# A change to a kernel

A Trainium2 kernel in Tile. Each change is traced through the code before it is run; then its result is given, and at the end why.

## The inputs

From the reference program:

~~~python
D_MODEL = 1024
BATCH = 1
SEQ = 2048
DEPTH = 1
DEC_BATCH = 8
DEC_SEQ = 4
PAST_LEN = 16384
PAGE_SIZE = 128
D_MIX = D_MODEL
W_A = D_MIX // 2
W_B = D_MIX - W_A
H_A = 8
HD_A = W_A // H_A
CONV_W = 4
LRU_C = 8.0
S5_GROUP = 16
G_B = W_B // S5_GROUP
N_S5 = 64
D_FF = 4 * D_MODEL
ALPHA = (2.0 * DEPTH) ** 0.25
BETA = (8.0 * DEPTH) ** -0.25
LN_EPS = 1e-5
kernel_name = "hymba_rglru_s5_deepnorm_adaln_step"
~~~

The reference program's inputs, by name, type and shape:

~~~text
x_prompt: float32 [1, 2048, 1024]
x_sample: float32 [8, 4, 1024]
state_conv: float32 [1, 8, 3, 512]
state_rglru_h: float32 [1, 8, 512]
state_s5_re: float32 [1, 8, 32, 64]
state_s5_im: float32 [1, 8, 32, 64]
c_prompt: float32 [1, 1024]
c_sample: float32 [8, 1024]
ada_w: float32 [1, 1024, 6144]
ada_b: float32 [1, 6144]
in_proj: float32 [1, 1024, 1536]
conv_w: float32 [1, 4, 512]
conv_b: float32 [1, 512]
rg_wr: float32 [1, 8, 64, 64]
rg_br: float32 [1, 8, 64]
rg_wi: float32 [1, 8, 64, 64]
rg_bi: float32 [1, 8, 64]
rg_lam: float32 [1, 512]
s5_a_re: float32 [1, 32, 64]
s5_a_im: float32 [1, 32, 64]
s5_log_dt: float32 [1, 32]
s5_b_re: float32 [1, 32, 64, 16]
s5_b_im: float32 [1, 32, 64, 16]
s5_c_re: float32 [1, 32, 16, 64]
s5_c_im: float32 [1, 32, 16, 64]
s5_d: float32 [1, 32, 16]
glu_w: float32 [1, 512, 512]
glu_b: float32 [1, 512]
out_proj: float32 [1, 1024, 1024]
ln1_g: float32 [1, 1024]
ln1_b: float32 [1, 1024]
mlp_w1: float32 [1, 1024, 4096]
mlp_b1: float32 [1, 4096]
mlp_w2: float32 [1, 4096, 1024]
mlp_b2: float32 [1, 1024]
ln2_g: float32 [1, 1024]
ln2_b: float32 [1, 1024]
~~~

## The kernel

This version passes the check below. Parts that the changes do not touch are left out, as marked.

~~~python
import math
from contextlib import ExitStack
import concourse.bass as bass
import concourse.tile as tile
from concourse import mybir
from concourse.masks import make_identity
from concourse._compat import with_exitstack
F32 = mybir.dt.float32
F32R = mybir.dt.float32r
I32 = mybir.dt.int32
AF = mybir.ActivationFunctionType
ALU = mybir.AluOpType
PSUM = bass.MemoryType.PSUM
DRAM = bass.MemoryType.DRAM
P = 128
D = 1024
KD = D // P
TP = 2048
NS, JS = 8, 4
TS = NS * JS
T = TP + TS
FF = 4096
G, NST, KC = 32, 64, 16
L = 8
NCH = TP // L
NC2 = NCH + 2 * NS
ALPHA = 2.0 ** 0.25
EPS = 1e-5
MAGIC = 12582912.0
@with_exitstack
def trunk(ctx: ExitStack, tc: tile.TileContext, *args):
    nc = tc.nc
    a = dict(zip(_INS, args[: len(_INS)]))
    outs = args[len(_INS):]
    (o_yp, o_ys, o_cp, o_hp, o_srp, o_sip, o_cs, o_hs, o_srs, o_sis) = outs
    V, S, Q, PE, SP = nc.vector, nc.scalar, nc.gpsimd, nc.tensor, nc.sync
    def tt(eng, out, in0, in1, op):
        return eng.tensor_tensor(out=out, in0=in0, in1=in1, op=op)
    def mul(eng, out, x, y):
        return tt(eng, out, x, y, ALU.mult)
    def add(eng, out, x, y):
        return tt(eng, out, x, y, ALU.add)
    def sub(eng, out, x, y):
        return tt(eng, out, x, y, ALU.subtract)
    def ts(eng, out, in0, s1, s2=None, op0=ALU.mult, op1=ALU.add):
        if s2 is None:
            eng.tensor_scalar(out, in0, s1, None, op0)
        else:
            eng.tensor_scalar(out, in0, s1, s2, op0, op1)
    def stt(out, in0, s, in1, op0=ALU.mult, op1=ALU.add):
        return V.scalar_tensor_tensor(out, in0, s, in1, op0, op1)
    def act(out, in_, f, **kw):
        return S.activation(out, in_, f, **kw).ins
    def f32(ap):
        return ap.bitcast(F32)
    def after_all(firsts, thens):
        for x in thens:
            for y in firsts:
                tc.add_manual_dep(x, y.name, mybir.DependencyInfo(mybir.DependencyClass.NoSync,
                                                                  mybir.DependencyReason.DATA), reason="table order")
    def split(hi, lo, src, eng):
        act(hi, src, AF.Copy)
        return sub(eng, lo, src, f32(hi))
    cst = ctx.enter_context(tc.tile_pool(name="cst", bufs=1))
    dr = ctx.enter_context(tc.tile_pool(name="dr", bufs=1, space=DRAM))
    def ctile(shape, nm, dt=F32):
        return cst.tile(shape, dt, tag=nm, name=nm)
    def dtile(shape, nm):
        return dr.tile(shape, F32, tag=nm, name=nm)
    Hd = dtile([KD, P, T], "Hd")
    Ud = dtile([4, L, P, NC2], "Ud")
    Yd = dtile([4, L, P, NC2], "Yd")
    Gd = dtile([4, P, T], "Gd")
    Xd = dtile([4, P, T], "Xd")
    Nd = dtile([KD, P, T], "Nd")
    Od = {g: dtile([4, 4, P, 704], f"Od{g}") for g in (1, 2)}
    Cd = dtile([2, 2, KD, P, 348], "Cd")
    BCd = dtile([4, P, 2, 8, P], "BCd")
    Td = dtile([240, 512], "Td")
    ident = ctile([P, P], "ident")
    make_identity(nc, ident)
    rowsA = [("ada_b", 48)]
    rowsB = [("mlp_b1", 32), ("conv_w", 16), ("conv_b", 4), ("rg_br", 4), ("rg_bi", 4), ("rg_lam", 4), ("glu_b", 4),
             ("mlp_b2", 8), ("ln1_g", 8), ("ln1_b", 8)]
    vec = {}
    mods = ctile([P, 48, 9], "mods")
    sc1p = ctile([P, KD, 9], "sc1p")
    cT = ctile([P, KD, 32], "cT")
    V.memset(cT, 0.0)
    sel = ctile([P, 2, 9], "sel")
    for n in range(2):
        add(V, sel[:, n, :], ident[:, 64 * n:64 * n + 9], ident[:, 64 * n + 32:64 * n + 41])
    ada_w = a["ada_w"][0]
    SH1, SC1, G1, SH2, SC2, G2 = [mods[:, 8 * i:8 * i + 8, :] for i in range(6)]
    xp = a["x_prompt"][0]
    xs = a["x_sample"].rearrange("s j d -> (s j) d")
    inw = a["in_proj"][0]
    xst = {}
    def rpool(name, bufs=1):
        return tc.tile_pool(name=name, bufs=bufs, side="right", reuse_waits="tile")
    def lpool(name, bufs=1):
        return tc.tile_pool(name=name, bufs=bufs, reuse_waits="tile")
    def bank(name, bufs=1):
        return tc.tile_pool(name=name, bufs=bufs, space=PSUM, reuse_waits="tile")
    psum = ctx.enter_context(bank("ps"))
    def ptile(shape, tag, nm):
        return psum.tile(shape, F32, tag=tag, name=nm, bufs=2)
    rp = ctx.enter_context(lpool("rp"))
    def raw_tile(nm):
        return rp.tile([P, D], F32, tag="raw", name=nm, bufs=3)
    stage = [raw_tile]
    last_pair = [None]
    wpa = ctx.enter_context(lpool("wpa"))
    wpb_cm = lpool("wpb")
    wpb = wpb_cm.__enter__()
    def wslot(nm, which, pool, bufs=5):
        return pool.tile([P, D], F32R, tag="w" + which, name=which + nm, bufs=bufs)
    def wpair(nm, src, eng, pool, view=None, scale=None, after_ins=None, hi_on_v=False):
        raw = stage[0]("r" + nm)
        with tc.issue_after(after_ins) if after_ins is not None else ExitStack():
            last_pair[0] = SP.dma_start(raw if view is None else view(raw), src).ins
        wh, wl = wslot(nm, "h", pool), wslot(nm, "l", pool)
        if scale is None:
            if hi_on_v:
                V.tensor_copy(wh, raw)
                sub(eng, wl, raw, f32(wh))
            else:
                split(wh, wl, raw, eng)
        else:
            ts(V, wh, raw, scale)
            stt(wl, raw, scale, f32(wh), ALU.mult, ALU.subtract)
        return wh, wl
    def by_k(t):
        return t.rearrange("p (k c) -> p k c", k=KD)
    def ada_load(sec, k, t):
        last_pair[0] = SP.dma_start(t, ada_w[k * P:(k + 1) * P, sec * D:(sec + 1) * D]).ins
        return t
    def ada_mm(pa, k, ws):
        for e, w in enumerate(ws):
            for n in range(2):
                q = 64 * n + 32 * e
                PE.matmul(pa[q:q + 32, :], cT[:, k + e, :], w[:, n * 512:n * 512 + 512], start=(k == 0),
                          stop=(k == KD - 2), tile_position=(0, q))
    def ada_fin(pa, sec):
        sb = raw_tile(f"adasb{sec}")[:, 0:512]
        V.tensor_copy(sb, pa)
        pm = ptile([P, 4, 2, 9], "C", f"pm{sec}")
        for k in range(4):
            PE.matmul(pm[:, k, :], sb[:, k * P:k * P + P], sel, start=True, stop=True)
        add(V, mods[:, sec * 8:sec * 8 + 8, :].rearrange("p (n k) s -> p k n s", n=2), pm,
            vec["ada_b"][:, sec * 8:sec * 8 + 8].rearrange("p (n k) -> p k n", n=2).unsqueeze(3).to_broadcast([P, 4, 2, 9]))
    def load_w(m, eng, pool, after_ins=None):
        wh, wl = wpair(f"win{m}", inw[:, m * P:m * P + P].rearrange("(k p) c -> p k c", p=P), eng, pool, by_k,
                       after_ins=after_ins)
        return by_k(wh), by_k(wl)
    RAW_GATE = (6, 7)
    GLU_BANKS, OUT_BANKS = "AB", "DB"
    def small(nm, n=4):
        return ctile([P, n], nm)
# ... lines 160 to 166 left out
    def rg_consts():
        z = small("z")
        ez = small("ez")
        s0 = small("s0")
        s1 = small("s1")
        lam = vec["rg_lam"]
        ts(V, z, lam, -1.0, None, ALU.mult)
# ... lines 174 to 177 left out
        mul(V, s0, s0, ez)
        mul(V, s1, s0, s0)
        acc = small("spacc")
        ts(V, acc, s1, 2.0 / 19.0, 2.0 / 17.0)
        for d in (15, 13, 11, 9, 7, 5, 3, 1):
            mul(V, acc, acc, s1)
            ts(V, acc, acc, 2.0 / d, None, ALU.add)
        mul(V, acc, acc, s0)
# ... lines 186 to 189 left out
    def rg_tile(rg, nm, tag, dt=F32, bufs=1, w=288):
        return rg.tile([P, 4, w], dt, tag=tag, name=nm, bufs=bufs)
    def rg_weights(rg):
        wgh = rg.tile([P, 2, 4, P], F32R, tag="wgh", name="wgh")
        wgl = rg.tile([P, 2, 4, P], F32R, tag="wgl", name="wgl")
        wgr = rg.tile([P, 2, 4, P], F32, tag="xc", name="wgr", bufs=2)
        Q.memset(wgr, 0.0)
        for g, key in enumerate(("rg_wr", "rg_wi")):
# ... lines 198 to 201 left out
        sct = rg.tile([24, 512], F32, tag="rr", name="sct")
        SP.dma_start(sct, a["state_conv"][0].rearrange("s w f -> (s w) f"))
        sht = rg.tile([8, 512], F32, tag="gi", name="sht")
# ... lines 205 to 209 left out
        xas = rg.tile([P, 4, NS, 7], F32, tag="xas", name="xas")
        V.tensor_copy(xas[:, :, :, 0:3], pst[:, :, 0:24].rearrange("p f (s w) -> p f s w", w=3))
        h0s = rg.tile([P, 4, NS], F32, tag="h0s", name="h0s")
        V.tensor_copy(h0s, pst[:, :, 24:32])
        rgs.update(wgh=wgh, wgl=wgl, xas=xas, h0s=h0s, h=None)
    def rg_conv(rg, pi):
        last = pi == 7
# ... lines 217 to 243 left out
    def rg_gates(rg, pi):
# ... lines 245 to 259 left out
        if pi:
            after_all(rgs[pi - 1]["root"], sig)
        b.update(rr=rr, gi=gi, th=th, sig=sig)
    def rg_scan(rg, pi):
        b = rgs[pi]
# ... lines 265 to 280 left out
        if last:
            a0 = rr[:, :, npr:n].rearrange("p f (s j) -> p f s j", j=JS)[:, :, :, 0]
            b0 = gi[:, :, npr:n].rearrange("p f (s j) -> p f s j", j=JS)[:, :, :, 0]
            t8 = rg.tile([P, 4, NS], F32, tag="t8", name="t8")
# ... lines 285 to 290 left out
        hp = rg.tile([P, 4], F32, tag="hp", name=f"hp{pi}", bufs=2)
# ... lines 292 to 298 left out
        yh = pool.tile([P, 4, 288], F32R, tag="yah", name=f"yah{pi}")
        yl = pool.tile([P, 4, 288], F32R, tag="yal", name=f"yal{pi}")
        split(yh[:, :, :n], yl[:, :, :n], gt[:, :, :n], Q)
        b["ya"] = (yh, yl)
    with lpool("ab") as ab:
        def halves(nm):
            return [(ab.tile([P, 4, 288], F32R, tag="hh", name=f"{nm}h{q}", bufs=4),
                     ab.tile([P, 4, 288], F32R, tag="hl", name=f"{nm}l{q}", bufs=4)) for q in range(2)]
        def proj(w, hs, nt, nm):
            wh, wl = w
            acc = ptile([P, 288], "A", nm)
            for k in range(KD):
                hh, hl = hs[k // 4]
                kk = k % 4
                PE.matmul(acc[:, :nt], wh[:, k, :], hh[:, kk, :nt], start=(k == 0), stop=False)
                PE.matmul(acc[:, :nt], wh[:, k, :], hl[:, kk, :nt], start=False, stop=False)
                PE.matmul(acc[:, :nt], wl[:, k, :], hh[:, kk, :nt], start=False, stop=(k == KD - 1))
            return acc
        def piece(hb):
            return hb * 256, 256 + (TS if hb == 7 else 0)
        u_out = {}
        WX = V, Q, Q, Q
        XB, WB = 4, 4
        def load_x(hb):
            xst[hb] = []
            for i in range(2):
                x = f32(wslot(f"x{hb}_{i}", "lh"[i], wpb))
                with tc.issue_after(u_out[hb - XB] if hb > 4 else last_pair[0]):
                    last_pair[0] = SP.dma_start(x, xp[hb * 256 + i * P:hb * 256 + i * P + P, :]).ins
                xst[hb].append(x)
        def make_h(hb):
            t0, nt = piece(hb)
            hfs = [ab.tile([P, 4, 288], F32, tag="hf", name=f"hf{hb}_{q}", bufs=2) for q in range(2)]
# ... lines 332 to 375 left out
        BARE = 2
        free = iter(["hh", "hl"] * 4)
        def early_tile(nm):
            return ab.tile([P, 4, 288], F32, tag=next(free), name=nm, bufs=4).rearrange("p f t -> p (f t)")[:, 0:D]
# ... lines 380 to 390 left out
        for nm, rows in (("A", rowsA), ("B", rowsB)):
            n = sum(r for _, r in rows)
            rt = ab.tile([P, 4, 288], F32, tag="hf", name="rt" + nm, bufs=2)[:, 0, 0:P]
# ... lines 394 to 399 left out
        def ada_early(sec, tile_):
            pa = ptile([P, 512], "D", f"pa{sec}")
            for k in range(0, KD, 2):
                ada_mm(pa, k, [ada_load(sec, k + e, tile_(f"ada{sec}_{k + e}")) for e in range(2)])
                for _ in range(2):
                    if vjobs:
                        S.dma_start(*vjobs.pop(0))
            return pa
        def vec_fin(nm):
            rt, rows, n = vec.pop(nm)
            ps = ptile([P, P], "C", "vps" + nm)
            PE.transpose(ps[:, :n], rt[:n, :], ident[:n, :n])
            vt = ctile([P, n], "vec" + nm)
            V.tensor_copy(vt, ps[:, :n])
            o = 0
            for key, r in rows:
                vec[key] = vt[:, o:o + r]
                o += r
# ... lines 418 to 435 left out
        def put_u(hb, m, xb, shift=None):
            ncc = 32 + (16 if hb == 7 else 0)
            if shift is not None:
                ts(V, xb[:, :, 0:32], xb[:, :, 0:32], shift, None, ALU.add)
            u_out[hb] = SP.dma_start(Ud[m, :, :, hb * 32:hb * 32 + ncc].rearrange("j p c -> p j c"), xb[:, :, :ncc]).ins
        for hb in range(8):
# ... lines 442 to 449 left out
            for m in range(4):
# ... lines 451 to 456 left out
                else:
                    xb = ab.tile([P, L, 48], F32, tag="stg", name=f"xb{hb}_{m}", bufs=4)
# ... lines 459 to 463 left out
                if hb >= BARE:
                    put_u(hb, m, xb)
            if not hb:
                ada_fin(pa0, 0)
                rg_consts()
        pair, s5_fin = s5r
        def load_h(hb):
            t0, nt = piece(hb)
            hs = halves(f"b{hb}")
            for q in range(2):
                hh, hl = hs[q]
                hf = ab.tile([P, 4, 288], F32, tag="hf", name=f"hg{hb}_{q}", bufs=2)
# ... lines 476 to 491 left out
        RG_AT = 5
        PAIR_U = [2.0 * i for i in range(16)] + [99]
        for hb in range(8):
# ... lines 495 to 503 left out
                gate_ps[0] = lambda nm: ptile([P, 512], "B", nm)
# ... lines 505 to 511 left out
            for m in range(8):
# ... lines 513 to 517 left out
                st = ab.tile([P, 384], F32, tag="stg", name=f"st{hb}_{m}", bufs=4)
# ... lines 519 to 525 left out
                        pa = ptile([P, 512], "D", f"pa{sec}")
# ... lines 527 to 532 left out
    AG = ctile([P, KD], "AG")
    AB = ctile([P, KD, 9], "AB")
# ... lines 535 to 545 left out
    def rstd_of(pool, mv, nm, np_):
        r = pool.tile([P, 1], F32, tag="rstd", name=nm, bufs=2)[:np_]
        v = pool.tile([P, 1], F32, tag="rvar", name=nm + "v", bufs=2)[:np_]
        t = pool.tile([P, 1], F32, tag="rtmp", name=nm + "t", bufs=2)[:np_]
        ts(V, v, mv[:, 1:2], EPS, None, ALU.add)
        V.tensor_scalar(t.bitcast(I32), v.bitcast(I32), 1, None, ALU.arith_shift_right)
        V.tensor_scalar(r.bitcast(I32), t.bitcast(I32), -1.0, 1597463007.0, ALU.mult, ALU.add)
        ts(V, v, v, -0.5, None, ALU.mult)
        for _ in range(3):
            stt(t, r, v, r, ALU.mult, ALU.mult)
            stt(r, t, 1.5, r, ALU.add, ALU.mult)
        return r
    HW = 348
    p5 = []
    last_w = [None]
    groups = [(0, 696, 348), (696, 692, 346), (1388, 660, 346)]
    NCK = FF // P // 2
    h2 = {}
    def h2_tile(pool, nm, gidx, n):
        h2[nm] = [pool.tile([P, 4, n * HW], F32R, tag=f"h2{nm}{x}", name=f"h2{nm}{x}{gidx}") for x in "hl"]
    def affine(x, ks, gidx, on_v=False):
# ... lines 567 to 578 left out
    def sums(ra, rb, w):
        a1, a2, b1, b2 = ra[..., :w], ra[..., w:], rb[..., :w], rb[..., w:]
        sub(V, a1, a2, a1)
        sub(V, a2, b2, a2)
        sub(V, b2, b2, a1)
        sub(V, b1, b1, b2)
    def h2_put(nm, kk, o, x, eng):
        n = x.shape[-1]
        ks = kk if isinstance(kk, int) else slice(*kk)
        split(h2[nm][0][:, ks, o:o + n], h2[nm][1][:, ks, o:o + n], x, eng)
    def first_rows(kk, hs, tile_):
        g0, npr, w = groups[0]
        rr = []
        for h in hs:
            r = tile_(f"nf{kk}_{h}_{len(hs)}")[:, :2 * w]
            last_w[0] = SP.dma_start(r, Nd[4 * h + kk, :, g0:g0 + 2 * w]).ins
            affine(r.unsqueeze(1), (4 * h + kk,), 0, len(hs) == 1)
            rr.append(r)
        return rr
    def first_h(tile_):
        w = groups[0][2]
        for nm, n in (("b1", 1), ("t13", 2), ("t42", 2)):
            h2_tile(p5r, nm, 0, n)
        for kk in range(4):
            ra, rb = first_rows(kk, (0, 1), tile_)
            h2_put("b1", kk, 0, ra[:, :w], Q)
            sums(ra, rb, w)
            h2_put("t13", kk, 0, ra, Q)
            h2_put("t42", kk, 0, rb, V)
    def first_b2(tile_):
        h2_tile(p5[0], "b2", 0, 2)
        for kk in range(4):
            rb, = first_rows(kk, (1,), tile_)
            h2_put("b2", kk, 0, rb, V if kk % 2 else Q)
    def stage_h(gidx, kk, tile_):
        g0, npr, w = groups[gidx]
        n = 2 * w
        rr = []
        for h in range(2):
            r = tile_(f"nh{gidx}_{kk}_{h}")[:, :n]
            with tc.issue_after(last_w[0]):
                SP.dma_start(r, Nd[4 * h + kk, :, g0:g0 + n])
            affine(r.unsqueeze(1), (4 * h + kk,), gidx)
            rr.append(r)
        Bd = Od[gidx]
        SP.dma_start(Bd[0, kk, :, :w], rr[0][:, :w])
        SP.dma_start(Bd[1, kk, :, :n], rr[1])
        sums(rr[0], rr[1], w)
        SP.dma_start(Bd[2, kk, :, :n], rr[0])
        SP.dma_start(Bd[3, kk, :, :n], rr[1])
    def conv_h(gidx, tile_):
        w = groups[gidx][2]
        for i, nm in enumerate(("b1", "b2", "t13", "t42")):
            h2_tile(p5[0] if nm == "b2" else p5r, nm, gidx, 2 if i else 1)
        e = 0
        for nm, i, o in (("b1", 0, 0), ("b2", 1, 0), ("b2", 1, w), ("t42", 3, 0), ("t13", 2, 0), ("t42", 3, w),
                         ("t13", 2, w)):
            for kk in (0, 2):
                x = tile_(f"h{nm}{gidx}_{o}_{kk}")[:, :2 * w].rearrange("p (k t) -> p k t", k=2)
                with tc.issue_after(last_w[0]):
                    SP.dma_start(x, Od[gidx][i, kk:kk + 2, :, o:o + w].rearrange("k p t -> p k t"))
                h2_put(nm, (kk, kk + 2), o, x, CE[gidx - 1][e])
            e += 1
            yield
    CE = (Q, V, Q, Q, Q, V, V), (Q, V, Q, Q, Q, V, V)
    w1, w2 = a["mlp_w1"][0], a["mlp_w2"][0]
    turn4 = {"s": 0, "r": 0}
    SLOTS, RAWS = ["hhhhhs"], ["ltltltltl"]
    def quad(kind, nm):
        pat = (SLOTS if kind == "s" else RAWS)[0]
        x = pat[turn4[kind] % len(pat)]
        turn4[kind] += 1
        t = p5[0].tile([P, D], F32R, tag="slot" + x, name=nm, bufs=1 if x == "s" else 4) if x in "st" else wslot(nm, x, wpa)
        return t if kind == "s" else f32(t)
    def w_load(t, src):
        with ExitStack() as es:
            if last_w[0] is not None:
                es.enter_context(tc.issue_after(last_w[0]))
            last_w[0] = SP.dma_start(t, src).ins
    def operand(nm, v):
        t = quad("s", nm)
        hi, lo = (t[:, 512 * i:512 * i + 512].rearrange("p (a b) -> p a b", a=v.shape[1]) for i in range(2))
        split(hi, lo, v, Q)
        return hi, lo
    def order_of(gidx, c):
        if c:
            return "a11", "a12", "s2", "s1", "s3", "s4", "a22"
        return ("a11", "a12", "s4", "s2", "s1", "s3", "a22") if gidx else ("a11", "s2", "s1", "s3", "a22", "a12", "s4")
    def weights(gidx, c):
        nm = f"{gidx}_{c}"
        r = []
        for h in range(2):
            t = stage[0](f"rw1{h}_{nm}").rearrange("p (k c) -> p k c", k=4)
            w_load(t, w1[512 * h:512 * h + 512, c * 256:c * 256 + 256].rearrange("(k p) c -> p k c", p=P))
            r.append(t)
        a11, a21 = r[0][:, :, 0:P], r[0][:, :, P:2 * P]
        a12, a22 = r[1][:, :, 0:P], r[1][:, :, P:2 * P]
        at = {"a11": a11, "a12": a12, "a22": a22, "s1": a21, "s2": a11, "s3": a21, "s4": a12}
        ops, led = {}, False
        for key in order_of(gidx, c):
            if key[0] == "s" and not led:
                led = True
                add(V, a21, a21, a22)
                sub(V, a11, a21, a11)
            if key == "s3":
                sub(V, a21, a22, a11)
            elif key == "s4":
                sub(V, a12, a12, a11)
            ops[key] = operand(f"w1{key}_{nm}", at[key])
        return ops
    def weights2(gidx, c):
        r = []
        for f in range(2):
            t = stage[0](f"rw2{f}_{gidx}_{c}")
            w_load(t, w2[(2 * c + f) * P:(2 * c + f) * P + P, :])
            r.append(t)
        return [[operand(f"w2{f}{s_}_{gidx}_{c}", r[f][:, 512 * s_:512 * s_ + 512].unsqueeze(1)) for f in range(2)]
                for s_ in range(2)]
    p4_cm = lpool("p4")
    p4 = p4_cm.__enter__()
    turns = {}
    def rot(tags, nm):
        turns[tags] = turns.get(tags, -1) + 1
        return ptile([P, 512], tags[turns[tags] % len(tags)], nm)
    gate_ps[0] = lambda nm: rot(GLU_BANKS, nm)
    ya_pool[0] = p4
    rg_scan(rg, 1)
    def glu_in(pi):
        last = pi == 7
        npr = 256
        n = npr + (TS if last else 0)
        c0, ncp = pi * 32, 32
        ncc = ncp + (16 if last else 0)
        if pi:
            gy = p4.tile([P, 4, 288], F32, tag="gy", name=f"gy{pi}")
        else:
            gy = raw_tile("gy0").rearrange("p (f t) -> p f t", f=4)
        for f in range(4):
            SP.dma_start(gy[:, f, :npr].rearrange("p (i c) -> p i c", i=L),
                         Yd[f, :, :, c0:c0 + ncp].rearrange("i p c -> p i c"))
        if last:
            Q.tensor_copy(gy[:, :, npr:n], ysm)
        if pi:
            gyh = p4.tile([P, 4, 288], F32R, tag="gyh", name=f"gyh{pi}")
            gyl = p4.tile([P, 4, 288], F32R, tag="gyl", name=f"gyl{pi}")
        else:
            gyh, gyl = (wslot("gy0", x, wpb).rearrange("p (f t) -> p f t", f=4) for x in "hl")
        split(gyh[:, :, :n], gyl[:, :, :n], gy[:, :, :n], Q)
        return gy, gyh, gyl
    gy0 = glu_in(0)
    gw = []
    for k in range(2):
        wh, wl = wpair(f"glu{k}", a["glu_w"][0][2 * k * P:2 * k * P + 2 * P, :].rearrange("(k p) c -> p k c", p=P), V, wpa,
                       lambda t: t.rearrange("p (k c) -> p k c", k=2))
        gw.append((wh.rearrange("p (k c) -> p k c", k=2), wl.rearrange("p (k c) -> p k c", k=2)))
    hgb = p4.tile([P, 4], F32, tag="hgb", name="hgb")
    ts(V, hgb, vec["glu_b"], 0.5, None, ALU.mult)
    wo = []
    for k in range(KD):
        wo.append(wpair(f"wo{k}", a["out_proj"][0][k * P:k * P + P, :], V if k < 4 else Q, wpa if k < 3 else wpb,
                        scale=0.5 if k >= 4 else None, hi_on_v=k < 4))
    def g1_rows(dst, col, np_):
        g1x = raw_tile(f"g1x{np_}").rearrange("p (k t) -> p k t", k=KD)
        if col == 0:
            V.tensor_copy(g1x, G1[:, :, 0:1].to_broadcast([P, KD, P]))
        else:
            for k in range(KD):
                V.tensor_copy(g1x[:, k, :TS].rearrange("p (s j) -> p s j", j=JS),
                              G1[:, k, 1:9].unsqueeze(2).to_broadcast([P, NS, JS]))
        for half in range(2):
            pr = ptile([P, 4, P], "C", f"g1p{np_}_{half}")[:np_]
            for q in range(4):
                PE.transpose(pr[:, q, :], g1x[:, half * 4 + q, :np_], ident)
            act(dst[:np_, half * 512:half * 512 + 512], pr.rearrange("p q t -> p (q t)"), AF.Copy)
    ys = raw_tile("ysmp")[:, :512].rearrange("p (f i h s) -> p f i h s", f=4, i=L, h=2)
    ysm = p4.tile([P, 4, TS], F32, tag="ysm", name="ysm")
# ... lines 755 to 758 left out
    def glu_block(pi):
# ... lines 760 to 763 left out
        yh = p4.tile([P, 4, 288], F32R, tag="ybh", name=f"ybh{pi}", bufs=2)
        yl = p4.tile([P, 4, 288], F32R, tag="ybl", name=f"ybl{pi}", bufs=2)
# ... lines 766 to 791 left out
    def out_block(pi, ya, yb):
        t0 = pi * 256
        tiles = ([(256, TS, True)] if pi == 7 else []) + [(0, P, False), (P, P, False)]
        for ti, (o, w, smp) in enumerate(tiles):
# ... lines 796 to 798 left out
            if smp:
# ... lines 800 to 808 left out
                os_ = p4.tile([P, D], F32, tag="res", name="os")
            for half in range(2):
# ... lines 811 to 826 left out
                stt(xt[:w, hs], xt[:w, hs], ALPHA, ac[:w, :])
            work = lambda *x, at=(pi, ti, xt, w, smp, t0 + o): norm(*at, *x)
            if pi == 7 and ti in DEFER:
                deferred.append(work)
            else:
                work(p4)
    DEFER = (1, 2)
    deferred = []
    def norm(pi, ti, xt, w, smp, t, pool):
        st = pool.tile([P, 2, 6], F32, tag="st5", name=f"st_{pi}_{ti}", bufs=2)
        mv = pool.tile([P, 2], F32, tag="mv5", name=f"mv_{pi}_{ti}", bufs=2)
# ... lines 838 to 846 left out
        else:
            nT = pool.tile([P, D], F32, tag="res", name=f"nT{pi}_{ti}").rearrange("p (k t) -> p k t", k=KD)
# ... lines 849 to 855 left out
    def state_out():
        for nm, src, n in (("h", hout, 36), ("c", cout, 108)):
            pst = ptile([P, P], "C", "pst" + nm)[:n]
            PE.transpose(pst, src.rearrange("p f i -> p (f i)"), ident)
            ho = p4.tile([P, P], F32, tag="o" + nm, name="o" + nm)[:n]
# ... lines 861 to 871 left out
    g1r = p4.tile([P, D], F32, tag="g1r", name="g1r")
    g1_rows(g1r, 0, P)
    rg_conv(rg, 2)
    for pi in range(8):
# ... lines 876 to 879 left out
        if pi == 7:
# ... lines 881 to 883 left out
            def spare(tags, bufs, n):
                it = iter(tags * 3)
                return lambda nm: p4.tile([P, n], F32, tag=next(it), name=nm, bufs=bufs)
            stage[0] = spare(("ybh", "ybl"), 2, D)
            SLOTS[0] = "hl"
            wts = weights(0, 0)
            turn4["s"] = 4
            SLOTS[0] = "hhhhhs"
            stage[0] = spare(("gy", "gyh", "gyl"), 1, 2 * HW)
            first_h(stage[0])
# ... lines 894 to 904 left out
    with lpool("p5") as p5_:
        p5.append(p5_)
        acc = p5_.tile([P, 4, 4, HW], F32, tag="acc", name="acc")
        PRODUCTS = (("a11", "b11", True, (0,)), ("s1", "t1", False, (2, 3)), ("a12", "b21", False, (0,)),
                    ("s2", "t2", True, (2,)), ("s4", "b22", False, (2,)), ("s3", "t3", True, (3,)),
                    ("a22", "t4", True, (1,)))
        def block(q):
            return acc[:, 2 * q:2 * q + 2].rearrange("p a j t -> p (a j) t")
        def mlp1(gidx, c, wts=None):
            g0, npr, w = groups[gidx]
            ops = wts or weights(gidx, c)
            nm = f"{gidx}_{c}"
            hid = [p5_.tile([P, 2, HW], F32, tag="hid", name=f"hid{q}_{nm}", bufs=8) for q in range(2)]
            hid = [t[:, :, :w] for t in hid]
            def prod(key, rt, o, on=None):
                ps = rot(M1_BANKS, f"m1{key}_{nm}")[:, :w] if on is None else on
                wh, wl = ops[key]
                hh, hl = h2[rt]
                for k in range(4):
                    for i, (x, h) in enumerate(((wh, hh), (wh, hl), (wl, hh))):
                        PE.matmul(ps, x[:, k, :], h[:, k, o:o + w], start=(on is None and k + i == 0),
                                  stop=(k == 3 and i == 2), skip_group_check=on is not None)
                return ps
            def vt(v):
                return p5r.tile([P, HW], F32, tag="v", name=f"{v}_{nm}", bufs=3)[:, :w]
            def bias(f):
                return vec["mlp_b1"][:, 2 * c + f:2 * c + f + 1]
            def square(v, on_act=False):
                if on_act:
                    act(v, v, AF.Relu)
                    act(v, v, AF.Square)
                else:
                    stt(v, v, 0.0, v, ALU.max, ALU.mult)
            def put(f, q, ps, s):
                v = hid[q][:, f, :]
                stt(v, ps, bias(f), s, ALU.add, ALU.add)
                square(v, SQA[2 * f + q])
            s1, u2, u4 = vt("s1"), vt("u2"), vt("u4")
            v01, v10 = hid[1][:, 0, :], hid[0][:, 1, :]
            x = p5_s = None
            for key in order_of(gidx, c):
                if key == "a11":
                    x = prod(key, "b1", 0)
                    act(s1, x, AF.Copy)
                elif key == "a12":
                    put(0, 0, prod(key, "b2", 0), s1)
                elif key == "s2":
                    prod(key, "t42", w, x)
                    act(u2, x, AF.Copy)
                elif key == "s1":
                    p5_s = prod(key, "t13", 0)
                    add(V, u4, p5_s, u2)
                    if gidx and not c:
                        add(V, v01, v01, u4)
                        square(v01, SQA[1])
                elif key == "s3":
                    prod(key, "t13", w, x)
                    act(u2, x, AF.Copy)
                    put(1, 1, p5_s, u2)
                elif key == "s4":
                    ps = prod(key, "b2", w)
                    if gidx and not c:
                        act(v01, ps, AF.Identity, bias=bias(0))
                    else:
# ... lines 969 to 975 left out
        def behind(key, nm):
            return tc.issue_after(lows[nm]) if key in BEH else ExitStack()
        def part(nm, v):
            hh = p5_.tile([P, 2, HW], F32R, tag="hidh", name="h" + nm, bufs=PB)[:, :, :v.shape[2]]
            hl = p5_.tile([P, 2, HW], F32R, tag="hidl", name="l" + nm, bufs=PB)[:, :, :v.shape[2]]
            lows[nm.split('_', 1)[1]] = split(hh, hl, v, V).ins
            return hh, hl
        def mlp2_seven(gidx, c0, hids, steps=None):
            g0, npr, w = groups[gidx]
            pairs = []
            for i in range(0, len(hids), 2):
                av = {}
                for key, c, h in (("a11", 0, 0), ("a21", 0, 1), ("a22", 1, 1), ("a12", 1, 0)):
                    t = stage[0](f"q{key}_{gidx}_{c0 + i}").rearrange("p (f d) -> p f d", f=2)
                    r0 = 2 * (c0 + i + c) * P
                    w_load(t, w2[r0:r0 + 2 * P, 512 * h:512 * h + 512].rearrange("(f p) d -> p f d", p=P))
                    av[key] = t
                pairs.append((f"{gidx}_{c0 + i}", av, {"b11": hids[i][0], "b12": hids[i][1], "b21": hids[i + 1][0],
                                                       "b22": hids[i + 1][1]}))
            def lead(av, key, dst, x, y, op=sub):
                op(V, av[dst], av[x], av[y])
                av[key] = av[dst]
            def tail(bv, key, dst, x, y):
                sub(V, bv[dst], bv[x], bv[y])
                bv[key] = bv[dst]
            def prepare(l, nm, av, bv):
                if l == "s1":
                    with behind("s1", nm):
                        lead(av, "s1", "a21", "a21", "a22", add)
                    with behind("t1", nm):
                        tail(bv, "t1", "b12", "b12", "b11")
                elif l == "s2":
                    with behind("s2", nm):
                        lead(av, "s2", "a11", "s1", "a11")
                    with behind("t2", nm):
                        tail(bv, "t2", "t1", "b22", "t1")
                elif l == "s4":
                    with behind("s4", nm):
                        lead(av, "s4", "a12", "a12", "s2")
                elif l == "s3":
                    with behind("s3", nm):
                        lead(av, "s3", "s1", "a22", "s2")
                    with behind("t3", nm):
                        tail(bv, "t3", "b11", "t2", "b11")
                elif l == "a22":
                    with behind("t4", nm):
                        tail(bv, "t4", "b21", "b21", "t2")
            taken = [c0 > 0] * 4
            banks = None
            for l, r, grows, to in PRODUCTS:
                rs = []
                for nm, av, bv in pairs:
                    prepare(l, nm, av, bv)
                    rs.append(part(f"{r}_{nm}", bv[r]))
                fresh = not (grows and banks)
                if not grows:
                    ps = [rot(M2_BANKS, f"m2{l}_{gidx}_{c0}_{b}")[:, :w] for b in range(4)]
                else:
# ... lines 1034 to 1036 left out
                for s_ in range(2):
                    for n, ((nm, av, bv), (hh, hl)) in enumerate(zip(pairs, rs)):
                        wh, wl = operand(f"w2{l}{s_}_{nm}", av[l][:, :, 256 * s_:256 * s_ + 256])
                        for jj in range(2):
                            js = slice(jj * P, jj * P + P)
                            for f in range(2):
                                for e, (x, h) in enumerate(((wh, hh), (wh, hl), (wl, hh))):
                                    PE.matmul(ps[2 * s_ + jj], x[:, f, js], h[:, f, :], start=(fresh and n + f + e == 0),
                                              stop=(n == len(pairs) - 1 and f + e == 3), skip_group_check=not fresh)
                    for b in (2 * s_, 2 * s_ + 1):
                        for q in to:
# ... lines 1048 to 1056 left out
        def finish(gidx, av, r, k, t, n):
            np_ = max(0, min(n, groups[gidx][1] - t))
            if np_:
                act(av[:, :np_], av[:, :np_], AF.Identity, scale=G2[:, k, 0:1], bias=AB[:, k, 0:1])
            if np_ < n:
                sv = av[:, np_:n].rearrange("p (s j) -> p s j", j=JS)
                mul(V, sv, sv, G2[:, k, 1:9].unsqueeze(2).to_broadcast([P, NS, JS]))
                add(V, sv, sv, AB[:, k, 1:9].unsqueeze(2).to_broadcast([P, NS, JS]))
            stt(av, r, AG[:, k:k + 1], av)
        def mlp2_plain(gidx, sts, t0, n, ahead=None):
            g0, npr, w = groups[gidx]
            ops = [(wh, hh[:, f, t0:t0 + n], hl[:, f, t0:t0 + n]) for wh, (hh, hl) in sts for f in range(2)]
            for dt_ in (0, 4, 1, 5, 2, 6, 3, 7):
                ds_ = slice(dt_ % 4 * P, dt_ % 4 * P + P)
                if ahead:
                    ahead.pop(0)()
                ps = rot("AB" if t0 else "ABCD", f"m2_{gidx}_{t0}_{dt_}")
                for i, (wh, hh, hl) in enumerate(ops):
                    xh, xl = wh[dt_ // 4][i % 2]
                    PE.matmul(ps[:, :n], xh[:, 0, ds_], hh, start=(i == 0), stop=False)
                    PE.matmul(ps[:, :n], xh[:, 0, ds_], hl, start=False, stop=False)
                    PE.matmul(ps[:, :n], xl[:, 0, ds_], hh, start=False, stop=(i == len(ops) - 1))
                for q in range(2):
                    lo, hi = max(t0, q * w), min(t0 + n, q * w + w)
                    mid = min(hi, npr)
                    if lo < hi:
                        av = block(q)[:, dt_, lo - q * w:mid - q * w]
                        if dt_ in ON_ACT[t0 > 0] and mid - lo > P:
                            ft = p5r.tile([P, HW], F32, tag="v", name=f"ft_{t0}_{dt_}", bufs=3)[:, :mid - lo]
                            act(ft, ps[:, lo - t0:mid - t0], AF.Copy, scale=G2[:, dt_, 0:1])
                            add(Q, av, av, ft)
                        else:
                            stt(av, ps[:, lo - t0:mid - t0], G2[:, dt_, 0:1], av)
                    if mid < hi:
                        t32 = p5_.tile([P, NS, JS], F32, tag="t32", name=f"t32_{dt_}", bufs=2)
                        mul(V, t32, ps[:, mid - t0:hi - t0].rearrange("p (s j) -> p s j", j=JS),
                            G2[:, dt_, 1:9].unsqueeze(2).to_broadcast([P, NS, JS]))
                        av = block(q)[:, dt_, mid - q * w:hi - q * w].rearrange("p (s j) -> p s j", j=JS)
                        add(V, av, av, t32)
        def spill(gidx):
            w = groups[gidx][2]
            for i in (0, 2, 3, 1):
                k = 4 * (i % 2)
                SP.dma_start(Cd[gidx, i // 2, k:k + 4, :, :w].rearrange("k p t -> p k t"), acc[:, i, :, :w])
        def ln2(gidx, q, o, w, gb, last=False, ends=((0, 0), (0, 0)), banks="CC"):
            g0, npr, hw = groups[gidx]
            t = q * hw + o
            if gidx == 2:
                y = quad("r", f"y5_{gidx}{q}_{o}")
                src = block(q)[:, :, o:o + w]
            else:
                y = raw_tile(f"y5_{gidx}{q}_{o}")
                src = y.rearrange("p (k t) -> p k t", k=KD)[:, :, :w]
                res = p5_.tile([P, D], F32, tag="res", name=f"n5_{gidx}{q}_{o}").rearrange("p (k t) -> p k t", k=KD)[:, :, :w]
# ... lines 1111 to 1115 left out
            with tc.high_priority():
                st = p5_.tile([P, 2, 6], F32, tag="st5", name=f"st5_{gidx}{q}_{o}", bufs=2)
# ... lines 1118 to 1125 left out
                mv = p5_.tile([P, 2], F32, tag="mv5", name=f"mv5_{gidx}{q}_{o}", bufs=2)
                V.bn_aggr(mv[:w], st[:w])
                rs = p5_.tile([P, 1], F32, tag="rs5", name=f"rs5_{gidx}{q}_{o}", bufs=2)[:w]
# ... lines 1129 to 1134 left out
                hv = p5_.tile([P, 2], F32, tag="hv5", name=f"hv5_{gidx}{q}_{o}", bufs=2)[:w]
# ... lines 1136 to 1138 left out
                if not last:
                    nm = p5_.tile([P, 1], F32, tag="nm5", name=f"nm5_{gidx}{q}_{o}", bufs=2)[:w]
# ... lines 1141 to 1147 left out
                        act(y[:w, hs], pts[half][:w, :], AF.Identity, scale=rs, bias=nm)
            if last:
                return
            n = min(w, npr - t)
            for i, hs in enumerate((slice(0, 512), slice(512, D))):
                mul(V if ends[i][0] else Q, y[:w, hs], y[:w, hs], gb[0][:w, hs])
                add(V if ends[i][1] else Q, y[:w, hs], y[:w, hs], gb[1][:w, hs])
            SP.dma_start(o_yp[0, g0 + t:g0 + t + n, :], y[:n, :])
            if n < w:
                SP.dma_start(o_ys.rearrange("s j d -> (s j) d"), y[n:w, :])
        def ln2_rows(gidx):
            gb = []
            for key in ("ln2_g", "ln2_b"):
                t = raw_tile(f"{key}{gidx}")
                src = a[key]
                SP.dma_start(t, bass.AP(tensor=src.tensor, offset=src.offset, ap=[[0, P], [1, D]]))
                gb.append(t)
            return gb
        BEH = ("s4", "t3", "t4")
        SQA = (0, 1, 1, 1)
        PB = 3
        M1_BANKS, M2_BANKS, X_BANKS = "ADB", "CD", "ABAB"
        LATE = range(2, 14, 2)
        STAGE = range(4, 12)
        epst = sel[:, 0, 0:1]
        V.memset(epst, EPS)
        stage[0] = lambda nm: quad("r", nm)
        nxt = weights(0, 1)
        parts_ = iter("hlhl")
        first_b2(lambda nm: f32(p5_.tile([P, 2, HW], F32R, tag="hid" + next(parts_), name=nm, bufs=PB)).rearrange("p f t -> p (f t)"))
        late = []
        DEFC = 0
        for gidx in range(3):
            c0 = 0
            while c0 < NCK - 2 * (gidx == 2):
                hids = []
                for c in range(c0, min(c0 + 4, NCK - 2 * (gidx == 2))):
                    hids.append(mlp1(gidx, c, wts))
                    wts, nxt = nxt, None
                    if c == DEFC:
                        while deferred:
                            deferred.pop(0)(p5_)
                    if late and c in LATE:
                        q, o = late.pop(0)
                        if gb is None:
                            gb = ln2_rows(gidx - 1)
                        ln2(gidx - 1, q, o, min(P, groups[gidx - 1][2] - o), gb)
                    if not gidx and c in STAGE:
                        i = STAGE.index(c)
                        stage_h(1 + i // 4, i % 4, raw_tile)
                steps = None
                if gidx < 2 and c == NCK - 1:
                    steps = conv_h(gidx + 1, raw_tile)
                mlp2_seven(gidx, c0, hids, steps)
                if steps:
                    wts = weights(gidx + 1, 0)
                    for _ in steps:
                        pass
                    spill(gidx)
                c0 += len(hids)
            late = [(q, o) for q in range(2) for o in range(0, groups[gidx][2], P)]
            gb = None
        hids = [mlp1(2, c) for c in (NCK - 2, NCK - 1)]
        g0, npr, w = groups[2]
        sts = []
        for i, tag in enumerate(("b1", "t42")):
            h2_tile(p5r, tag, 3, 1 if i == 0 else 2)
            hh, hl = (t.rearrange("p k t -> p (k t)")[:, :4 * w].rearrange("p (f t) -> p f t", f=2) for t in h2[tag])
            for q in range(2):
                split(hh[:, :, q * w:q * w + w], hl[:, :, q * w:q * w + w], hids[i][q], V)
            sts.append((weights2(2, NCK - 2 + i), (hh, hl)))
            SLOTS[0] = "slll"
            turn4["s"] = 0
        def fin_row(k):
            r = raw_tile(f"na{k}")[:, :2 * w]
            SP.dma_start(r, Nd[k, :, g0:g0 + 2 * w])
            for q in range(2):
                finish(2, block(q)[:, k, :w], r[:, q * w:q * w + w], k, q * w, w)
        rows = [lambda k=k: fin_row(k) for k in (0, 4, 1, 5, 2, 6, 3, 7)]
        PARTS = ((0, 436, ((0, 116), (116, 115), (231, 115), (346, 90))), (436, 256, ((564, 128), (436, 128))))
        ON_ACT = (), (0, 4)
        VV, VQ, QQ = (1, 1), (1, 0), (0, 0)
        ENDS = (VQ, VQ), (QQ, QQ), (VQ, VQ), (QQ, QQ), (VQ, VV), None
        LT_BANKS = "CC", "DD", "CC", "DD", "AB", "CC"
        for e, (t0, n, tiles) in enumerate(PARTS):
            mlp2_plain(2, sts, t0, n, rows if e == 0 else None)
            if e == 0:
                gb = ln2_rows(2)
            for i, (o, m) in enumerate(tiles):
                q = o // w
                ln2(2, q, o - q * w, m, gb, e == len(PARTS) - 1 and i == len(tiles) - 1, ENDS[4 * e + i],
                    LT_BANKS[4 * e + i])
def expf(V, ts, stt, tt, small, out, x, n):
    kf = small("ex_k", n)
    r = small("ex_r", n)
    p = small("ex_p", n)
    ts(V, r, x, -87.0, 88.0, ALU.max, ALU.min)
    ts(V, kf, r, 1.4426950408889634, MAGIC)
    ts(V, kf, kf, -MAGIC, None, ALU.add)
    stt(r, kf, -0.693359375, r)
    stt(r, kf, 2.12194440054690581e-4, r)
    coef = [1.0 / 5040, 1.0 / 720, 1.0 / 120, 1.0 / 24, 1.0 / 6, 0.5, 1.0, 1.0]
    ts(V, p, r, coef[0], coef[1])
    for c in coef[2:]:
        tt(V, p, p, r, ALU.mult)
        ts(V, p, p, c, None, ALU.add)
    ki = small("ex_i", n).bitcast(I32)
    ts(V, kf, kf, 127.0, 8388608.0, ALU.add, ALU.mult)
    V.tensor_copy(ki, kf)
    tt(V, out, p, ki.bitcast(F32), ALU.mult)
def s5(ctx, nc, tc, a, outs, rpool, ps, ident, scratch, o):
    V, S, Q, PE, SP = nc.vector, nc.scalar, nc.gpsimd, nc.tensor, nc.sync
    mul, add, sub, ts, stt, act, f32, split, tt = (o[k] for k in (
        "mul", "add", "sub", "ts", "stt", "act", "f32", "split", "tt"))
    (o_yp, o_ys, o_cp, o_hp, o_srp, o_sip, o_cs, o_hs, o_srs, o_sis) = outs
    Ud, Yd, BCd, Td = scratch
    W = 48
    last = o["last"]
    def load(out, in_):
        with tc.issue_after(last[0]):
            SP.dma_start(out, in_)
    PB = slice(32, 48)
    GB = slice(0, 32)
    top, bot = slice(0, 64), slice(64, 128)
    def tp(shape, nm):
        return ps(shape, "C", nm)
    def yp(shape, nm):
        return ps(shape, "B", nm)
    sc = ctx.enter_context(rpool("s5c"))
    def keep(shape, nm):
        return sc.tile(shape, F32, tag=nm, name=nm)
    rho = keep([P, 16], "rho")
    A4r = keep([P, 32], "A4r")
    A4i = keep([P, 32], "A4i")
    H0 = keep([P, 8, 32], "H0")
    H0w = keep([P, 8, 32], "H0w")
    VS = keep([P, 8, 32], "VS")
    FIN = keep([P, 2, 16], "FIN")
    Es = keep([P, 16, 2, 16], "Es")
    def turn(eng, E, f0, f1, w):
        src = E[:, :, :, 0:w]
        sh = list(src.shape)
        mul(eng, f0, src, E[:, :, 0:1, w - 1:w].to_broadcast(sh))
        mul(eng, f1, src, E[:, :, 1:2, w - 1:w].to_broadcast(sh))
        sub(eng, E[:, :, 0, w:2 * w], f0[:, :, 0], f1[:, :, 1])
        add(eng, E[:, :, 1, w:2 * w], f0[:, :, 1], f1[:, :, 0])
    with rpool("s5b") as pool:
        def one(shape, nm, dt=F32):
            return pool.tile(shape, dt, tag=nm, name=nm)
        def slot(shape, nm, i):
            return pool.tile(shape, F32, tag=f"slot{i}", name=nm)
        def small(nm, n=W):
            return one([P, n], "s5" + nm)
        rw = slot([W, 3, P], "rw", 0)
        for i, key in enumerate(("s5_a_re", "s5_a_im")):
# ... lines 1303 to 1341 left out
        PR = one([P, 9, W], "PR")
        PI = one([P, 9, W], "PI")
# ... lines 1344 to 1349 left out
        for w in (1, 2, 4):
            br = PR[:, w:w + 1, :].to_broadcast([P, w, W])
            bi = PI[:, w:w + 1, :].to_broadcast([P, w, W])
            lo, hi = slice(1, 1 + w), slice(1 + w, 1 + 2 * w)
            mul(V, t0[:, :w], PR[:, lo], br)
            mul(V, t1[:, :w], PI[:, lo], bi)
            sub(V, PR[:, hi], t0[:, :w], t1[:, :w])
            mul(V, t0[:, :w], PR[:, lo], bi)
            mul(V, t1[:, :w], PI[:, lo], br)
            add(V, PI[:, hi], t0[:, :w], t1[:, :w])
        mul(V, rho, mag[:, PB], mag[:, PB])
        mul(V, rho, rho, rho)
# ... lines 1362 to 1385 left out
        for dst, key in ((Br, "s5_b_re"), (Bi, "s5_b_im")):
# ... lines 1387 to 1404 left out
        for dst, s0, half, sg, src in ((Q1, 7, top, 1, PR), (Q1, 7, bot, 1, PI), (Q2, 7, top, -1, PI),
                                       (Q2, 7, bot, 1, PR), (R1, 1, top, 1, PR), (R1, 1, bot, -1, PI),
                                       (R2, 1, top, -1, PI), (R2, 1, bot, -1, PR)):
# ... lines 1408 to 1410 left out
        CT = []
        for i, key in enumerate(("s5_c_re", "s5_c_im")):
# ... lines 1413 to 1435 left out
        for i, key in enumerate(("state_s5_re", "state_s5_im")):
# ... lines 1437 to 1440 left out
        for src, dst in ((sr, H0), (sw, H0w)):
# ... lines 1442 to 1448 left out
        for b in range(4):
            gs = slice(8 * b, 8 * b + 8)
            Bx = slot(shp, f"Bx{b}", 0)
            CA = slot(shp, f"CA{b}", 1)
            tm = slot(shp, f"tm{b}", 2)
            def pb(q):
                return q[:, gs, :].unsqueeze(3).to_broadcast(shp)
            def kb(q):
                return q.unsqueeze(2).to_broadcast(shp)
# ... lines 1458 to 1497 left out
    def pt_(shape, nm, tag, dt=F32, bufs=1):
        return pool.tile(shape, dt, tag=tag, name=nm, bufs=bufs)
    def pair(p, spare):
        b, q = divmod(p, 4)
        g0 = 2 * q
        U = pt_([P, 2, NC2], f"U{p}", "U", bufs=2)
# ... lines 1504 to 1506 left out
        M = pt_([P, 2, 2, P], f"M{p}", "M", bufs=2)
# ... lines 1508 to 1510 left out
        SP.dma_start(Tf, bass.AP(tensor=td.tensor, offset=td.offset, ap=[[512, P], [16 * 512, 8], [1, 32]]))
        E = pt_([P, 2, NCH], f"E{p}", "E", bufs=2)
# ... lines 1513 to 1597 left out
_INS = ["x_prompt", "x_sample", "state_conv", "state_rglru_h", "state_s5_re", "state_s5_im", "c_prompt", "c_sample",
# ... lines 1599 to 1601 left out
_OUTS = [((1, 2048, 1024), "float32"), ((8, 4, 1024), "float32"), ((1, 1, 3, 512), "float32"),
# ... lines 1603 to 1605 left out
def kernel(**inputs):
# ... lines 1607 to 1613 left out
    for name in _INS:
        v = _np.ascontiguousarray(inputs[name])
        arrays[f"in_{name}_dram"] = v
        args.append(nc.dram_tensor(f"in_{name}_dram", v.shape, _mybir.dt.from_np(v.dtype), kind="ExternalInput").ap())
    for i, (shape, dtype) in enumerate(_OUTS):
        dt = _mybir.dt.from_np(_np.dtype(dtype))
        args.append(nc.dram_tensor(f"out_{i}_dram", shape, dt, kind="ExternalOutput").ap())
# ... lines 1621 to 1625 left out
~~~

## The check

Each version is built for the chip and then run in the instruction-level simulator with its race detector on. The run must end, and the outputs must be finite and agree with the reference within bounds. A version can fail by a data race, a semaphore race, a deadlock, NaN or inf, wrong values, a read of memory that it has not written, or a refusal by the build. The simulator fills memory that was never written with NaN and refuses most reads of bytes that still belong to an earlier tile. Tile gives a tile its slot at its first write; tiles of one tag take their slots in the order in which the code first writes them, while other ready work may be reordered; a deadlock over slots is found when the kernel is built.

## Change 1, to the kernel above

~~~diff
--- before.py
+++ after.py
@@ -77,6 +77,7 @@
     Cd = dtile([2, 2, KD, P, 348], "Cd")
     BCd = dtile([4, P, 2, 8, P], "BCd")
     Td = dtile([240, 512], "Td")
+    W1d = dr.tile([16, 7, P, D], F32, tag="W1d", name="W1d")
     ident = ctile([P, P], "ident")
     make_identity(nc, ident)
     rowsA = [("ada_b", 48)]
@@ -643,29 +644,41 @@
     CE = (Q, V, Q, Q, Q, V, V), (Q, V, Q, Q, Q, V, V)
     w1, w2 = a["mlp_w1"][0], a["mlp_w2"][0]
     turn4 = {"s": 0, "r": 0}
-    SLOTS, RAWS = ["hhhhhs"], ["ltltltltl"]
+    SLOTS, RAWS, READY = ["hhhhhs"], ["ltltltltl"], "hhhhhs"
+    turn4["c"] = 0
+    KEYS = ("a11", "a12", "a22", "s1", "s2", "s3", "s4")
     def quad(kind, nm):
-        pat = (SLOTS if kind == "s" else RAWS)[0]
+        pat = READY if kind == "c" else (SLOTS if kind == "s" else RAWS)[0]
         x = pat[turn4[kind] % len(pat)]
         turn4[kind] += 1
         t = p5[0].tile([P, D], F32R, tag="slot" + x, name=nm, bufs=1 if x == "s" else 4) if x in "st" else wslot(nm, x, wpa)
-        return t if kind == "s" else f32(t)
+        return f32(t) if kind == "r" else t
     def w_load(t, src):
         with ExitStack() as es:
             if last_w[0] is not None:
                 es.enter_context(tc.issue_after(last_w[0]))
             last_w[0] = SP.dma_start(t, src).ins
-    def operand(nm, v):
+    def both(t, n):
+        return [t[:, 512 * i:512 * i + 512].rearrange("p (a b) -> p a b", a=n) for i in range(2)]
+    def operand(nm, v, keep=None):
         t = quad("s", nm)
-        hi, lo = (t[:, 512 * i:512 * i + 512].rearrange("p (a b) -> p a b", a=v.shape[1]) for i in range(2))
+        hi, lo = both(t, v.shape[1])
         split(hi, lo, v, Q)
+        if keep is not None:
+            SP.dma_start(keep, f32(t))
         return hi, lo
+    def kept(nm, src, n):
+        t = quad("c", nm)
+        w_load(f32(t), src)
+        return both(t, n)
     def order_of(gidx, c):
         if c:
             return "a11", "a12", "s2", "s1", "s3", "s4", "a22"
         return ("a11", "a12", "s4", "s2", "s1", "s3", "a22") if gidx else ("a11", "s2", "s1", "s3", "a22", "a12", "s4")
     def weights(gidx, c):
         nm = f"{gidx}_{c}"
+        if gidx:
+            return {key: kept(f"w1{key}_{nm}", W1d[c, KEYS.index(key)], 4) for key in order_of(gidx, c)}
         r = []
         for h in range(2):
             t = stage[0](f"rw1{h}_{nm}").rearrange("p (k c) -> p k c", k=4)
@@ -684,7 +697,7 @@
                 sub(V, a21, a22, a11)
             elif key == "s4":
                 sub(V, a12, a12, a11)
-            ops[key] = operand(f"w1{key}_{nm}", at[key])
+            ops[key] = operand(f"w1{key}_{nm}", at[key], W1d[c, KEYS.index(key)])
         return ops
     def weights2(gidx, c):
         r = []
@@ -1210,6 +1223,8 @@
         hids = [mlp1(2, c) for c in (NCK - 2, NCK - 1)]
         g0, npr, w = groups[2]
         sts = []
+        SLOTS[0], RAWS[0] = "hhhh", "tttt"
+        turn4.update(s=0, r=0)
         for i, tag in enumerate(("b1", "t42")):
             h2_tile(p5r, tag, 3, 1 if i == 0 else 2)
             hh, hl = (t.rearrange("p k t -> p (k t)")[:, :4 * w].rearrange("p (f t) -> p f t", f=2) for t in h2[tag])
@@ -1218,6 +1233,8 @@
             sts.append((weights2(2, NCK - 2 + i), (hh, hl)))
             SLOTS[0] = "slll"
             turn4["s"] = 0
+        RAWS[0] = "ltltltltl"
+        turn4["r"] = 0
         def fin_row(k):
             r = raw_tile(f"na{k}")[:, :2 * w]
             SP.dma_start(r, Nd[k, :, g0:g0 + 2 * w])
~~~

### Trace

**1. The diff by hunk.**
- Hunk 1 adds the DRAM tile `W1d`, [16, 7, 128, 1024] F32, in pool `dr` under its own tag.
- Hunk 2 adds the pattern `READY`, the counter `turn4["c"]` and the list `KEYS`. `quad` now returns F32R for kinds "s" and "c". `both` and `kept` are new, and `operand` may store its tile. For gidx > 0, `weights` loads seven ready tiles (tags `wh`, `slots`).
- Hunk 3 makes group 0 store each operand to `W1d[c, KEYS.index(key)]`.
- Hunk 4 sets `SLOTS` to "hhhh" and `RAWS` to "tttt" before `weights2`, with both counters at 0.
- Hunk 5 restores `RAWS` and sets r = 0 before the tail's `ln2` calls.

**2. Indices and bytes.** `NCK = FF // P // 2` = 4096/128/2 = 16, so c runs 0..15 and fits dimension 0. `KEYS` has seven names, the same set as each `order_of` tuple. One tile is [128, 1024], and `both(t, 4)` gives two halves [128, 4, 128], covering columns 0..511 and 512..1023. `split` writes both halves in full, so `SP.dma_start(keep, f32(t))` reads no unwritten column. `W1d` takes 16·7·128·1024·4 = 58,720,256 bytes of HBM and no SBUF.

**3. Is every row written before it is read?** Group 0 calls `weights(0, 0)` before p5 and `weights(0, 1)` as `nxt`. `mlp1(0, c, None)` calls it for c = 2..15: after c = 0, `wts` is `nxt`, and after c = 1 it is None. That makes 16·7 stores. The first read is `weights(1, 0)`, after `mlp2_seven(0, 12, ...)` in the code. Group 2 reads c = 0..15, the last two through `mlp1(2, 14)` and `mlp1(2, 15)`. The store and the load are both on SP, and queue order would not order them. `W1d` is a Tile tile, however, so the RAW dependency becomes a wait on the store's semaphore.

**4. Are the kept values those that groups 1 and 2 used to compute?** Group 0 at c = 0 uses the order a11, s2, s1, s3, a22, a12, s4. The lead makes a21 = a21 + a22 and a11 = a21 − a11, after the plain a11 was taken. s3 becomes a22 − s2 after s1 was taken, and s4 becomes a12 − s2 after a12 was taken. The old group 1 order at c = 0 was a11, a12, s4, s2, s1, s3, a22. There the lead runs at s4, and s4 = a12 − s2 with the same s2. The order for c > 0 gives the same seven expressions. w1 does not depend on the token group, so the values match.

**5. Dtypes.** An F32R destination from an F32 source would be a cast, which belongs to the GpSimd queue only. Both transfers take `f32(t)` against F32 DRAM, so they are plain copies legal on SP. The bits of hi and lo are moved unchanged, already rounded by the F32R writes of `split`. PE then reads the tile as F32R although its last writer is a DMA through an F32 view. Whether the builder asks for an engine producer there, the Trainium skill does not say. Some risk stays, with no printed line deciding it.

**6. Do the slots of kinds "c" and "s" lock up?** Both use `wh` (5 slots) and `slots` (1). Group 1, c = 0 has counter 0, hence h h h h h s h: the seventh needs the first's slot, freed by the a11 matmuls. At c = 1 the counter is 7, giving h h h h s h h. `weights(2, 0)` has counter 112, 112 mod 6 = 4, hence h s h h h h h, where the seventh again needs the first. When the first is s (counter mod 6 = 5), the seventh is s too and needs the first. `mlp1` consumes in `order_of` order, the order of loading, so each wait points to an earlier consumption. `mlp2_seven` operands are likewise used immediately after creation, in order. The two separate counters can put two s tiles close together, which only adds waiting.

**7. Does the SP ordering close a cycle?** `w_load` sets `last_w[0]`, and `conv_h` issues loads under `tc.issue_after(last_w[0])`. After `wts = weights(gidx + 1, 0)`, any remaining `conv_h` loads sit behind kept load 7. Kept load 7 waits for a11 of `mlp1(gidx + 1, 0)`, which reads `h2["b1"]`. `b1` is the first item of `conv_h`. If that item ran only in `for _ in steps: pass`, this would be a cycle. `steps` is passed into `mlp2_seven` before `weights` is called, but the lines that advance it are left out. One advance there is enough, because it traces the `b1` loads under an older `last_w[0]`. Later items (b2, t42, t13) are not needed by a11, so their loads may follow kept load 7. The printed lines show no cycle, though this is the tightest new edge.

**8. Group 0 stores and slot release.** `weights(0, 0)` uses "hl": four h and three l tiles, within 5 each. Their stores read wpa, which outlives p4. Each slot's next writer must now also wait for the store, and that is a WAR dependency Tile tracks. The store waits for its own `split` on ACT and Pool.

**9. The raw pattern.** Before the tail, in groups 1 and 2 only `mlp2_seven` draws from `RAWS`, eight tiles per call for two pairs. Any nine consecutive draws of the period-9 pattern take five l and four t, exactly the slots available. The changed phase therefore cannot make eight live tiles exceed either tag.

**10. The tail.** `weights2(2, 14)` takes raws t, t and operands h, h, h, h. `weights2(2, 15)` takes t, t and s, l, l, l. That is four t of four, four h of five, one s and three l of five. The s slot's earlier holder is a kept or seven-product operand consumed earlier. Then `ln2` draws l t l t for part 0: l reaches five, and t reuses raws already split. Part 1 draws l, t; this l needs the first operand l freed. Its last matmuls are in `mlp2_plain` of part 1, which the code places before that `ln2`. That order is free of a cycle.

**11. PSUM and other engines.** No bank, matmul flag or compute operand changes. Removing the group 1 and 2 splits leaves PE waiting for the load's DMA through the tile dependency instead of for ACT and Pool.

**12. Weighing.** No fault follows from the printed lines. The riskiest new access is kept load 7 ahead of any remaining `conv_h` loads. It rests on a11 needing only `b1` and on `steps` being handed to `mlp2_seven` first. The second risk is a builder rule on DMA-written F32R operands. The forecast is that the version will pass; a slot deadlock is the likeliest alternative, followed by a refusal.

Verdict before the run: it passes the check (chance of passing: 75 in 100).

### Result

The version passed the check. It also gave the right result on a Trainium2 chip.

## Why change 1 passed

A near version deadlocked:

~~~text
DeadlockException: Deadlock detected!
Tile w200_2_15_22376 (needed by I-22377, InstActivation from kernel.py::53) is waiting for a slot of tag 'slots' of pool 'p5' (bufs=1); all of that tag's slots are held by w200_2_14_22354.
Tile m2_2_436_0_22704 (needed by I-22705, InstMatmult from kernel.py::1089) is waiting for a slot of tag 'A' of pool 'ps' (bufs=2); all of that tag's slots are held by m2_2_0_0_22396, m2_2_0_2_22488.
Tile m2_2_436_6_22793 (needed by I-22794, InstMatmult from kernel.py::1089) is waiting for a slot of tag 'B' of pool 'ps' (bufs=2); all of that tag's slots are held by m2_2_436_4_22723, m2_2_436_5_22759.
[cut]
~~~

From that version to this one:

~~~diff
--- before.py
+++ after.py
@@ -1224,4 +1224,6 @@
         g0, npr, w = groups[2]
         sts = []
+        SLOTS[0], RAWS[0] = "hhhh", "tttt"
+        turn4.update(s=0, r=0)
         for i, tag in enumerate(("b1", "t42")):
             h2_tile(p5r, tag, 3, 1 if i == 0 else 2)
@@ -1232,4 +1234,6 @@
             SLOTS[0] = "slll"
             turn4["s"] = 0
+        RAWS[0] = "ltltltltl"
+        turn4["r"] = 0
         def fin_row(k):
             r = raw_tile(f"na{k}")[:, :2 * w]
~~~

The riskiest place is the tail. `mlp2_plain` reads all eight `weights2` operands in both `PARTS`, so they must be live together. The second call uses "slll", and tag `slots` has one buffer, so the first call must take no s.

By the printed calls, the passing kernel counted 4 + 47·7 + 23·14 = 655 "s" draws before the tail. 655 mod 6 = 1 gives h h h h from "hhhhhs", so alignment protected it. With kept tiles counted under "c", only 15 `weights` calls after `weights(0, 0)` draw "s": 4 + 105 + 322 = 431, and 431 mod 6 = 5, an s first.

The near version's message shows this: `w200_2_15` waits for `slots`, held by `w200_2_14`. Part 0 needs the waiting tile, while the holder stays live through part 1. The waits on tags A and B are likely consequences.

`SLOTS[0]` set to "hhhh" with `turn4.update(s=0, r=0)` puts the first four operands on h and leaves s free. The rule comes from the code, confirmed by the message. Whether the `RAWS` resets are needed alone is not run.

The trace in hindsight. Step 10 decided it: four h, then s, l, l, l. It did not compute the counter without the reset (431 mod 6 = 5), so it missed why the added line matters, and step 12 ranked kept load 7 as riskiest instead.

Step 10 is false in "this l needs the first operand l freed": the five l slots hold three operands and two `ln2` tiles, and a slot freed by a part 0 `ln2` tile after its output store serves as well.

The result settles step 5's doubt about DMA-written F32R operands and step 7's about the slot order; step 7 rested on left-out lines that advance `steps`.

To carry over. When a change moves some draws off a shared rotating slot pattern, recount the counter at each later phase that holds several of its tiles live together, especially where a tag has one buffer.
